# A change to a kernel

A Trainium2 kernel in raw Bass. Each change is traced through the code before it is run; then its result is given, and at the end why.

## The inputs

From the reference program:

~~~python
D_MODEL = 1024
BATCH = 1
SEQ = 256
DEPTH = 2
MEM_LEN = 256
HEAD_DIM = 64
EPS = 1e-6
A_WIDTH = D_MODEL // 2
A_HEADS = A_WIDTH // HEAD_DIM
MOBA_BLOCK = 256
MOBA_TOPK = 3
MOBA_QCHUNK = 64
B_HEADS = 4
B_VW = D_MODEL // 4
B_DV = B_VW // B_HEADS
B_DK = B_DV // 2
B_KW = B_HEADS * B_DK
GATE_RANK = 16
GATE_TEMP = 16.0
GLA_CHUNK = 64
M_WIDTH = D_MODEL // 4
M_HEADS = 4
M_DH = M_WIDTH // M_HEADS
IN_SPLITS = (A_WIDTH, A_WIDTH, A_WIDTH, A_WIDTH,
             B_KW, B_KW, B_VW, B_VW, GATE_RANK,
             M_WIDTH, M_WIDTH)
IN_PROJ = sum(IN_SPLITS)
DEPTH_2 = 1
HG_HEADS = 8
HG_KDIM = 128
HG_VDIM = 128
HG_CHUNK = 64
HG_WIDTH_K = HG_HEADS * HG_KDIM
HG_WIDTH_V = HG_HEADS * HG_VDIM
MLA_HEADS = 8
MLA_Q_RANK = 384
MLA_KV_RANK = 256
MLA_NOPE = 128
MLA_ROPE = 64
MLA_VDIM = 128
MLA_QK_DIM = MLA_NOPE + MLA_ROPE
ROPE_THETA = 10000.0
Q_BLOCK = 128
N_BRANCH = 2
IN_COLS = sum(IN_SPLITS_2)
N_GROUPS = 8
EXPERTS_PER_GROUP = 8
TOP_K_IN_GROUP = 2
EXPERT_FF = 512
def setup_inputs(seed=0):
    out = dict(first_inputs(seed))
    for name, value in second_inputs(seed + 1).items():
        if name != "x":
            out[name + "_2"] = value
    return out
def setup_inputs(seed=0):
    import zlib
    import numpy as np
    out = dict(_drawn_inputs(seed))
    spreads = {}
    factors = {'g_pre': 4.266,
     'g_q_moba': 3.509,
     'g_k_moba': 7.122,
     'g_gla_out': 5.162,
     'g_mem': 8.0,
     'g_q_mem': 8.0,
     'g_k_mem': 7.326,
     'attn_norm_w_2': 3.013,
     'hg_out_norm_w_2': 21.8,
     'mla_q_norm_w_2': 8.0,
     'mla_kv_norm_w_2': 8.0,
     'router_group_b_2': 32.232,
     'router_expert_b_2': 46.352,
     'final_norm_w_2': 8.084,
     'hg_lower_bound_2': 4.0,
     'ffn_norm_w_2': 8.0,
     'router_group_w_2': 4.666,
     'router_expert_w_2': 4.92,
     'expert_w1_2': 4.604,
     'expert_w3_2': 4.298,
     'expert_w2_2': 4.328}
    for name, (base, spread) in spreads.items():
        noise = np.random.default_rng([zlib.crc32(name.encode()), seed]).standard_normal(out[name].shape)
        drawn = base * np.exp(spread * noise) if base else spread * noise
        out[name] = __import__('jax').numpy.asarray(drawn.astype(out[name].dtype))
    for name, factor in factors.items():
        out[name] = (out[name] * factor).astype(out[name].dtype)
    return out
~~~

## The kernel

This version passes the check below. Parts that the changes do not touch are left out, as marked.

~~~python
from collections import deque
from contextlib import ExitStack, nullcontext
import concourse.bass as bass
from concourse import mybir
F32 = mybir.dt.float32
I32 = mybir.dt.int32
F32R = mybir.dt.float32r
ALU = mybir.AluOpType
ACTF = mybir.ActivationFunctionType
AXX = mybir.AxisListType.X
D = 1024
NE = 64
CAP = 32
EPS = 1e-6
# ... lines 15 to 30 left out
EXP_LN = "natural_log_exp_and_others"
SILU = "silu_and_others"
# ... lines 33 to 50 left out
class Book:
    def __init__(self):
        self.value, self.count, self.dry = {}, {}, True
    def mark(self, sem, *names):
        n = self.count[sem.name] = self.count.get(sem.name, 0) + 1
        self.newest = (sem, n)
        for k in names:
            if self.dry:
                assert k not in self.value, k
                self.value[k] = (sem, n)
            else:
                assert self.value[k] == (sem, n), k
        return sem
    def also(self, *name):
        if self.dry:
            assert name not in self.value, name
            self.value[name] = self.newest
    def at(self, *name):
        return (None, 0) if self.dry else self.value[name]
    def ever(self, *name):
        return (None, 0) if self.dry else self.value.get(name, (None, 0))
# ... lines 72 to 75 left out
        self.e, self.met = e, {}
    def wait_ge(self, sem, value):
        if sem is not None and self.met.get(sem.name, 0) < value:
            self.met[sem.name] = value
            self.e.wait_ge(sem, value)
class Nothing:
    def then_inc(self, sem, by):
        return self
# ... lines 84 to 88 left out
    def value_load(self, ap):
        return 0
    def If(self, what):
        return nullcontext()
# ... lines 93 to 142 left out
def order_of_work(uses):
    P = Plan()
    add, get, put = P.add, P.get, P.put
# ... lines 146 to 156 left out
    last = len(uses) - 2
# ... lines 158 to 217 left out
        B = get()
# ... lines 219 to 264 left out
    def heads(l, what, bs):
# ... lines 266 to 274 left out
        def turned(t):
# ... lines 276 to 434 left out
        B = get()
        add("spread", B)
        put(B)
    def group(half):
# ... lines 439 to 446 left out
        for t in range(2):
# ... lines 448 to 452 left out
            def turned(t=t):
# ... lines 454 to 474 left out
    def compressed(what, n):
# ... lines 476 to 487 left out
        def turned(t):
# ... lines 489 to 497 left out
    def up_projections():
# ... lines 499 to 501 left out
        for half in range(2):
# ... lines 503 to 511 left out
            for t in range(2):
# ... lines 513 to 516 left out
                def turned(t=t, nt=nt, half=half):
# ... lines 518 to 593 left out
        live, before = [], None
# ... lines 595 to 651 left out
    def ends():
# ... lines 653 to 667 left out
        def turned():
            if len(P.pool) < 2:
                return False
            A, B = get(), get()
# ... lines 672 to 682 left out
        A, B = get(), get()
# ... lines 684 to 693 left out
def program(nc, A, out, cap=CAP):
    with ExitStack() as ctx:
        def sem(n):
            return ctx.enter_context(nc.semaphore(n))
# ... lines 698 to 702 left out
        flagi = ctx.enter_context(nc.sbuf_tensor("flagi", [1, 1], I32))
        posi = ctx.enter_context(nc.sbuf_tensor("posi", [128, 2], I32))
        def mem(kb, cols):
            a = int(kb * 256)
            return arena[:, a:a + cols]
        banks = [ctx.enter_context(nc.psum_tensor(f"ps{i}", [128, 512], F32)) for i in range(8)]
        def ps(B):
            return banks[B[0]]
        slots = [mem(16 * i, 4096) for i in range(7)]
# ... lines 712 to 719 left out
        xk = oG
        done_ = oG
# ... lines 722 to 773 left out
        fw = cst[:, 128:1152]
# ... lines 775 to 777 left out
        CT = [mem(176 + i, 256) for i in range(2)]
        H1s, H3s = mem(178, 512), mem(180, 512)
        hid = [mem(182, 128), mem(182.5, 128)]
        sil = [mem(183, 128), mem(183.5, 128)]
        Ys = mem(184, 1024)
# ... lines 783 to 786 left out
        cov = mem(197.5, 128).rearrange("p (t e) -> p t e", t=2)
# ... lines 788 to 801 left out
        SS = {n: sm(2) for n in (0, "mem", 1, 2, "cq", "ckv")}
# ... lines 803 to 809 left out
        guess = {what: (sm(n), sm(n)) for what, n in (("row", 2), ("heads", 16), ("gla", 4), ("hg", 4), ("c", 2))}
        sm_at[0] = 0
        SS[3], SS["end"] = sm(2), sm(2)
        guess["late"] = sm(2), sm(2)
# ... lines 814 to 822 left out
        s_cst, s_x, s_mem, s_pk = sem("s_cst"), sem("s_xl"), sem("s_ml"), sem("s_pk")
        s_first = [sem("s_first0"), sem("s_first1")]
        s_lb, s_wr, s_fw, s_out = sem("s_lb"), sem("s_wr"), sem("s_fw"), sem("s_out")
        s_gu = [sem("s_gu0"), sem("s_gu1")]
        s_w = [sem(f"s_w{i}") for i in range(7)]
        f_w = [sem(f"f_w{i}") for i in range(3)]
        s_last = [sem("s_last0"), sem("s_last1")]
        pe_mult, pe_turn, pe_full, pe_prob, pe_lin = (sem(n) for n in ("pe_mult", "pe_turn", "pe_full", "pe_prob", "pe_lin"))
        pe_moe, pe_x = sem("pe_moe"), sem("pe_x")
        act_hi, act_turned, act_out, act_norm, act_prob, act_lin = (
            sem(n) for n in ("act_hi", "act_turned", "act_out", "act_norm", "act_prob", "act_lin"))
        act_moe = sem("act_moe")
# ... lines 835 to 842 stand in the diff
        mark, at, ever = book.mark, book.at, book.ever
        NU = len(uses)
        def slot_of(u):
            s = 6 if u == NU - 1 else u % 2
            return slots[s][:, 0:uses[u][2] * uses[u][3]].rearrange("p (k n) -> p k n", k=uses[u][2])
        def landed(u, k=0):
            if u == 0:
# ... lines 850 to 855 left out
        def expert_slot(m):
            k = 8 if m % 3 < 2 else 4
            return slots[RING[m % 7]].rearrange("p (k n) -> p k n", k=k)
# ... lines 859 to 867 left out
        def turned(n, k2):
# ... lines 869 to 882 left out
        def in_runs(ap, n):
            return ap.rearrange("p (c k) -> p c k", k=n)
# ... lines 885 to 900 left out
        acc = [[banks[0], banks[1]], [banks[2], banks[3]]]
        B4, B5, B6, B7 = banks[4:8]
        FIRST = (0, 2, 4, 6, 1, 3, 5, 7)
        first_banks = banks[0], banks[1], banks[2], B7
        def tensor(e):
            w = Waits(e)
            def room(B):
                b, n = B
                w.wait_ge(*ever("outA", b, n - 1))
                w.wait_ge(*ever("outV", b, n - 1))
# ... lines 911 to 914 left out
            for kind, *s in plan.steps:
                if kind == "mult":
# ... lines 917 to 921 left out
                    for j, (t, c0, n, B, o) in enumerate(jobs):
                        if first and o == 0:
                            room(B)
                        last = j == len(jobs) - 1 or jobs[j + 1][3] != B
# ... lines 926 to 1106 left out
                elif kind == "qn":
                    u, half, h, B = s
                    W = slot_of(u)
# ... lines 1110 to 1119 left out
                elif kind == "qp":
                    u, half, t, nt, B = s
                    W = slot_of(u)
# ... lines 1123 to 1127 left out
                elif kind == "kn":
                    u, h, B = s
                    W = slot_of(u)
# ... lines 1131 to 1140 left out
                elif kind == "mla v":
                    u, t, half, B = s
                    W = slot_of(u)
# ... lines 1144 to 1200 left out
                elif kind == "turn x":
# ... lines 1202 to 1205 left out
                    for t in range(2):
                        w.wait_ge(*at("new x", 2, k0 // 4, t))
                        for k in range(4):
                            i = e.transpose(ps((A_, B)[k // 2])[:, k % 2 * 256 + t * 128:k % 2 * 256 + t * 128 + 128],
                                            xk[:, t, (k0 + k) * 128:(k0 + k) * 128 + 128], ident)
# ... lines 1211 to 1223 left out
                elif kind == "end":
                    book.also("end", s[0], "pe")
# ... lines 1226 to 1230 left out
            def scales(g):
                B = banks[3][:, 0:256] if g == 0 else B7[:, 256:512]
# ... lines 1233 to 1239 left out
            def gather(g, n, k):
                B = first_banks[n % 4][:, 0:256] if g == 0 else B7[:, 256:512]
                for half in range(2):
                    for t in range(2):
                        w.wait_ge(*at("glo", half, t))
                if g == 0:
                    w.wait_ge(*at("ranks out"))
                    if n >= 4:
                        w.wait_ge(*at("x", 0, FIRST[n - 4]))
                else:
                    w.wait_ge(*(at("x", g, k - 1) if k else at("r", g)))
                    w.wait_ge(*ever("ct", 8 * (g - 1) + k))
                for t in range(2):
                    w.wait_ge(*at("oh", "g", g, t))
                    for o in (ghi, glo):
                        i = e.matmul(B, o[:, t, k * 128:k * 128 + 128], OH[:, t].rearrange("p e s -> p (e s)"),
                                     start=t == 0 and o is ghi, stop=t == 1 and o is glo)
                i.then_inc(mark(pe_x, ("in x", g, k)), 1)
            def up(ex, which):
                q = ex % 8 * 32
                B = (B4, B5)[which]
                m = 3 * ex + which
                Wn, Xs = expert_slot(m), XS[ex // 8 % 2]
                w.wait_ge(*expert_landed(m))
                if ex:
                    w.wait_ge(*at("ys", ex - 1, which))
                for i in range(2):
                    for j in range(4):
                        k = 2 * j + i
                        w.wait_ge(*at("x", ex // 8, k))
                        o = e.matmul(B[32 * j:32 * j + 32, :], Xs[:, k, q:q + 32], Wn[:, k, :], start=i == 0, stop=i == 1)
                o.then_inc(mark(pe_moe, ("up", ex, which), ("expert", m)), 1)
            def combine(ex, h):
                w.wait_ge(*at("ct", ex))
                w.wait_ge(*at("ys", ex, h))
                for t in range(2):
                    i = e.matmul(acc[t][h][:, :], CT[ex % 2][:, t * 128:t * 128 + 128], Ys[:, h * 512:h * 512 + 512],
# ... lines 1277 to 1284 stand in the diff
                w.wait_ge(*at("hid", ex))
                w.wait_ge(*((s_last[h], 16) if ex == NE - 1 else expert_landed(m)))
                w.wait_ge(*at("h", ex, h))
                for j in range(4):
                    i = e.matmul(B[32 * j:32 * j + 32, :], hid[ex % 2][:, 32 * j:32 * j + 32], W2[:, j, h * 512:h * 512 + 512],
                                 start=True, stop=True)
# ... lines 1291 to 1321 stand in the diff
                    w.wait_ge(*at("hid", 0))
# ... lines 1323 to 1347 stand in the diff
                        if n:
                            w.wait_ge(fv_hid, n)
                        W = slots[i].rearrange("p (k n) -> p k n", k=8)
                        for k in range(8):
                            o = e.matmul(B[:, :], hT[:, k, t * 128:t * 128 + 128], W[:, k, :], start=k == 0, stop=k == 7)
                    o.then_inc(fp_up, 1)
                    w.wait_ge(fv_hid, n + 1)
                    if n:
                        w.wait_ge(fv_turned, n)
                    for j in range(4):
# ... lines 1358 to 1384 stand in the diff
            def use(want):
                if want != table[0]:
                    table[0] = want
                    e.preload_act_table_set(want)
            def run(o, i, f, scale=1.0, **more):
                if f in TABLES:
                    use(TABLES[f])
                return e.activation(o, i, f, scale=scale, **more)
            def copy(o, i, scale=1.0):
                return e.activation(o, i, ACTF.Copy, scale=scale)
            def phase(n):
                for q in ("pe", "act", "dve"):
                    w.wait_ge(*at("end", n, q))
            def root(what, width, *key):
                ms, r0 = (o[:, 0:width] for o in guess[what])
                use(EXP_LN)
                w.wait_ge(*at("ms", *key))
                run(r0, ms, ACTF.Ln).then_inc(mark(act_norm), 1)
                w.wait_ge(*book.newest)
                run(r0, r0, ACTF.Exp, scale=-0.5).then_inc(mark(act_norm, ("r0", *key)), 1)
            def squared(B, sq, heads, dim, *key):
                w.wait_ge(*ever("F", sq[0], sq[1], sq[2] - 1))
                w.wait_ge(*ever("FA", sq[0], sq[1], sq[2] - 1))
# ... lines 1408 to 1411 left out
                run(o, i, ACTF.Square).then_inc(mark(act_norm, ("squared", *key)), 1)
            for kind, *s in plan.steps:
                if kind == "stats sum":
                    n, = s
                    if n in (0, "mem"):
                        w.wait_ge(*((s_x, 16) if n == 0 else (s_mem, 16)))
                        run(oG[:, 0, :], (x if n == 0 else memx)[:, 0, :], ACTF.Square, accum_out=SS[n][:, 0:1]).then_inc(
# ... lines 1419 to 1421 left out
                elif kind == "turn":
# ... lines 1423 to 1425 left out
                    _, gain, hi, lo = turned(n, k2)
# ... lines 1427 to 1433 left out
                    if gain is None:
                        o = copy(hi, i)
                    else:
                        copy(hi[:, 0, :], i[:, 0, :], scale=gain[:, 0:1])
                        o = copy(hi[:, 1, :], i[:, 1, :], scale=gain[:, 1:2])
# ... lines 1439 to 1459 left out
                elif kind == "decay log":
# ... lines 1461 to 1465 left out
                    w.wait_ge(*ever("F", *sq[1][0:2], sq[1][2] - 1))
                    run(az, z, ACTF.Abs).then_inc(mark(act_norm), 1)
# ... lines 1468 to 1485 left out
                            copy(mv_[l][:, t, :], ps(bs[t])[:, 256:512], scale=SS["mem"][:, t:t + 1]).then_inc(
                                mark(act_out, ("V", "mem", l, t)), 1)
# ... lines 1488 to 1514 left out
                elif kind == "turn k":
# ... lines 1516 to 1521 left out
                    copy(dst[:, :, t * 128:t * 128 + 128], ps(B)[:, 0:n * 128].rearrange("p (j s) -> p j s", j=n),
                         scale=g8[what, l] if (what, l) in g8 else p(gain)).then_inc(mark(act_turned, ("qkT", what, l, t), ("outA", *B)), 1)
# ... lines 1524 to 1537 left out
                    src = ps(B) if a[0] == "mem" else place(a, i, "S")[0]
# ... lines 1539 to 1548 left out
                elif kind in ("gla exp", "hg exp"):
                    if kind == "gla exp":
                        l, t, DX, B, E = s
                        scale = 1.0 / 16.0
                    else:
                        g, t, h4, B, E = s
                        scale = 1.0
# ... lines 1556 to 1614 left out
                elif kind == "residual":
                    l, half, bs = s
                    cs = slice(half * 512, half * 512 + 512)
                    for t in range(2):
                        w.wait_ge(*at("new x", l, half, t))
                        run(ntb[t] if l == 2 else oG[:, t, cs], (xk if l == 2 else x)[:, t, cs], ACTF.Square,
                            accum_out=squares[:, 2 * half + t:2 * half + t + 1]).then_inc(
# ... lines 1622 to 1648 left out
                elif kind == "spread":
                    B, = s
                    w.wait_ge(*at("in", *B))
                    copy(spread, ps(B)[:, 0:256]).then_inc(mark(act_out, ("spread",), ("outA", *B)), 1)
# ... lines 1653 to 1658 left out
                elif kind == "i out":
                    half, bs = s
                    w.wait_ge(*at("r2", 2))
                    for t in range(2):
                        w.wait_ge(*at("in", *bs[t]))
                        copy(v[:, t, half * 512:half * 512 + 512], ps(bs[t])[:, :], scale=R2[2][:, t:t + 1]).then_inc(
# ... lines 1665 to 1673 left out
                elif kind == "c sq":
                    what, bs, sq = s
                    n = 384 if what == "cq" else 256
                    for t in range(2):
                        w.wait_ge(*at("in", *bs[t]))
                        w.wait_ge(*ever("F", *sq[t][0:2], sq[t][2] - 1))
                        w.wait_ge(*ever("FA", *sq[t][0:2], sq[t][2] - 1))
                        run(sqb[sq[t][1]][:, 0:n], ps(bs[t])[:, 0:n], ACTF.Square, accum_out=SS[what][:, t:t + 1]).then_inc(
# ... lines 1682 to 1684 left out
                elif kind == "turn ckv":
# ... lines 1686 to 1688 left out
                    copy(kpT[:, t * 128:t * 128 + 128], ps(B)[:, 256:384]).then_inc(
                        mark(act_turned, ("kp", t), ("outA", *B)), 1)
                elif kind == "qn":
# ... lines 1692 to 1695 left out
                    copy(qnT[:, half * 4 + h:half * 4 + h + 2, :].rearrange("p h s -> p (h s)"), ps(B)[:, :],
                         scale=192.0 ** -0.5).then_inc(mark(act_out, ("qn", half * 4 + h), ("outA", *B)), 1)
                elif kind == "turn qp":
                    half, t, nt, B = s
                    w.wait_ge(*at("in", *B))
                    copy(qpT[:, half * 2:half * 2 + 2, t * 128:t * 128 + 128],
                         ps(B)[:, 0:256].rearrange("p (j s) -> p j s", j=2), scale=192.0 ** -0.5).then_inc(
                        mark(act_turned, ("qp", half, t), ("outA", *B)), 1)
                elif kind == "kn":
                    u, h, B = s
                    w.wait_ge(*at("in", *B))
                    copy(knT[:, h:h + 2, :].rearrange("p h s -> p (h s)"), ps(B)[:, :]).then_inc(
                        mark(act_out, ("kn", h), ("outA", *B)), 1)
                elif kind == "mla v":
                    u, t, half, B = s
                    w.wait_ge(*at("in", *B))
                    copy(V[:, t, half * 512:half * 512 + 512], ps(B)[:, :]).then_inc(
                        mark(act_out, ("V", "mla", t, half), ("outA", *B)), 1)
                elif kind == "hg gate":
                    half, bs, sq = s
                    use(SILU)
                    for t in range(2):
                        w.wait_ge(*ever("F", *sq[t][0:2], sq[t][2] - 1))
                        w.wait_ge(*at("in", *bs[t]))
                        run(sqb[sq[t][1]], ps(bs[t])[:, :], ACTF.Silu, scale=SS[2][:, t:t + 1]).then_inc(
                            mark(act_out, ("hg silu", half, t), ("outA", *bs[t])), 1)
                elif kind == "gate out":
                    name, half, bs = s
                    use(SIGMOID)
                    phase("mixers")
                    for t in range(2):
                        w.wait_ge(*at("in", *bs[t]))
                        run((sa if name == "sa" else sb_)[:, t, half * 512:half * 512 + 512], ps(bs[t])[:, :],
                            ACTF.Sigmoid, scale=SS[2][:, t:t + 1]).then_inc(mark(act_out, (name, t, half), ("outA", *bs[t])), 1)
                elif kind == "table":
                    use(EXP_LN)
                elif kind == "end":
                    book.also("end", s[0], "act")
            w.wait_ge(*at("gx"))
# ... lines 1735 to 1777 stand in the diff
                    accum_out=ends[:, 2 * h + t:2 * h + t + 1]).then_inc(mark(act_norm, ("end squares", t, h)), 1)
            root("late", 2, "row", "end")
# ... lines 1780 to 1785 stand in the diff
                return e.tensor_copy(o, i)
            def tt(o, a, b, op):
                return e.tensor_tensor(o, a, b, op)
            def ts(o, a, s1, s2, op0, op1=None):
                if s2 is None:
                    return e.tensor_scalar(o, a, s1, None, op0)
                return e.tensor_scalar(o, a, s1, s2, op0, op1)
            def stt(o, a, s1, b, op0, op1):
                return e.scalar_tensor_tensor(out=o, in0=a, scalar=s1, in1=b, op0=op0, op1=op1)
            def total(o, i, op, negate=False):
                return e.tensor_reduce(o, i, AXX, op, negate=negate)
            def phase(n):
                for q in ("pe", "act", "dve"):
                    w.wait_ge(*at("end", n, q))
            def mean(what, ss, n, *key, eps=None):
                width = ss.shape[1]
                ms = guess[what][0][:, 0:width]
                if eps is None:
                    o = ts(ms, ss, 1.0 / n, EPS, ALU.mult, ALU.add)
                else:
                    each = width // eps.shape[1]
                    for t in range(eps.shape[1]):
                        part = slice(t * each, t * each + each)
                        o = ts(ms[:, part], ss[:, part], 1.0 / n, eps[:, t:t + 1], ALU.mult, ALU.add)
                o.then_inc(mark(dve_norm, ("ms", *key)), 1)
            def rsqrt(what, ss, *key):
                ms, r0 = (o[:, 0:ss.shape[1]] for o in guess[what])
                w.wait_ge(*at("r0", *key))
                tt(ss, r0, r0, ALU.mult).then_inc(mark(dve_norm), 1)
                w.wait_ge(*book.newest)
                tt(ss, ss, ms, ALU.mult).then_inc(mark(dve_norm), 1)
                w.wait_ge(*book.newest)
                ts(ss, ss, -0.5, 1.5, ALU.mult, ALU.add).then_inc(mark(dve_norm), 1)
                w.wait_ge(*book.newest)
                tt(ss, ss, r0, ALU.mult).then_inc(mark(dve_norm, ("rstd", *key)), 1)
                w.wait_ge(*book.newest)
            def summed(ss, sq, heads, dim, *key):
                w.wait_ge(*at("squared", *key))
                total(ss, sqb[sq[1]][:, 0:heads * dim].rearrange("p (h d) -> p h d", h=heads), ALU.add).then_inc(
# ... lines 1825 to 1828 left out
            def rotate(src, dst, nh, t, *names, factor=None):
# ... lines 1830 to 1833 left out
                def times(o, a, b):
                    if factor is None:
                        return tt(o, a, b, ALU.mult)
                    return stt(o, a, factor, b, ALU.mult, ALU.mult)
# ... lines 1838 to 1849 left out
            def low(half, t):
# ... lines 1851 to 1854 left out
                tt(glo[:, t, cs], xk[:, t, cs], ghi[:, t, cs].bitcast(F32), ALU.subtract).then_inc(
                    mark(dve_route, ("glo", half, t)), 1)
            for kind, *s in plan.steps:
# ... lines 1858 to 1862 left out
                elif kind == "stats sum":
                    n, = s
                    ss = SS[n]
# ... lines 1866 to 1940 left out
                elif kind == "heads sum":
                    l, what, sq = s
                    n, rows = HEADWISE[what][0], "mem" if what == "mk" else l
                    ss = SS[what]
# ... lines 1945 to 1948 left out
                elif kind == "heads norm":
                    l, what, bs, nt = s
                    n, width = HEADWISE[what]
                    ss = SS[what]
# ... lines 1953 to 2060 left out
                elif kind == "gla norm":
                    l, t, O = s
                    ss, o = SS["gla"][t], oG[:, t, 512:768]
# ... lines 2064 to 2074 left out
                elif kind == "hg norm":
                    g, t, O = s
                    ss = SS["hg"][t]
# ... lines 2078 to 2195 left out
                elif kind == "c norm":
                    what, bs, nt = s
                    n, ss = 384 if what == "cq" else 256, SS[what]
# ... lines 2199 to 2273 left out
            ts(ohg, before_g, 0.5, None, ALU.is_lt).then_inc(mark(dve_route), 1)
# ... lines 2275 to 2289 left out
            stt(rk, banks[6][:, 0:128].rearrange("p (t e) -> p t e", t=2), 1.0, Sel, ALU.add, ALU.mult).then_inc(
                mark(dve_route, ("ranks out",)), 1)
            w.wait_ge(*book.newest)
            def onehots(g):
                w.wait_ge(*ever("in x", g - 1, 7))
# ... lines 2295 to 2297 left out
            def scales(g):
                B = banks[3][:, 0:256] if g == 0 else B7[:, 256:512]
                w.wait_ge(*at("in r", g))
                copy(R, B).then_inc(mark(dve_moe, ("r", g)), 1)
            def weighted(g):
                for t in range(2):
                    w.wait_ge(*at("oh", "g", g, t))
                w.wait_ge(*at("cw"))
                w.wait_ge(*ever("in ct", 8 * g - 1))
                for t in range(2):
                    for j in range(4):
                        o = tt(OC[:, t, :, j, :], OH[:, t].bitcast(F32), bc(Cw[:, t, 8 * g:8 * g + 8], 2, CAP), ALU.mult)
                o.then_inc(mark(dve_moe, ("oc", g)), 1)
            def gathered(g, n, k):
                B = first_banks[n % 4][:, 0:256] if g == 0 else B7[:, 256:512]
                w.wait_ge(*at("r", g))
                w.wait_ge(*at("in x", g, k))
                if g >= 2:
                    w.wait_ge(*at("up", 8 * g - 9, 1))
                stt(XS[g % 2][:, k, :], B, p("gffn")[:, k:k + 1], R, ALU.mult, ALU.mult).then_inc(mark(dve_moe, ("x", g, k)), 1)
            onehots(0)
            scales(0)
            for n, k in enumerate(FIRST):
                gathered(0, n, k)
            ts(s8, before_e, 1.5, None, ALU.is_lt).then_inc(mark(dve_route), 1)
# ... lines 2323 to 2348 left out
            tt(Cw.rearrange("p t (g e) -> p t g e", g=8), bc(ohg, 3, 8), bc(c8, 2, 8), ALU.mult).then_inc(
                mark(dve_route, ("cw",)), 1)
            ts(cov, rk, float(cap), None, ALU.is_gt).then_inc(mark(dve_route), 1)
            w.wait_ge(*book.newest)
            tt(cov, cov, Cw, ALU.mult).then_inc(mark(dve_route), 1)
            w.wait_ge(*book.newest)
            for t in range(2):
# ... lines 2356 to 2377 stand in the diff
                    total(fl[0:1, 0:1], B6[0:1, 0:128], ALU.max).then_inc(mark(dve_moe, ("worst out",)), 1)
                    w.wait_ge(*book.newest)
# ... lines 2380 to 2428 stand in the diff
            w.wait_ge(s_fw, 16)
# ... lines 2430 to 2437 stand in the diff
            e.tensor_tensor_reduce(dump[3], x[:, 1, 512:1024], x[:, 1, 512:1024], 1.0, 0.0, ALU.mult, ALU.add,
                                   ends[:, 3:4]).then_inc(mark(dve_norm, ("end squares", 1, 1)), 1)
            for t, h in ((0, 0), (1, 0), (0, 1), (1, 1)):
                w.wait_ge(*at("end squares", t, h))
            tt(SS["end"], ends[:, 0:2], ends[:, 2:4], ALU.add).then_inc(mark(dve_norm), 1)
            w.wait_ge(*book.newest)
            mean("late", SS["end"], D, "row", "end")
            weigh(1)
            rsqrt("late", SS["end"], "row", "end")
# ... lines 2447 to 2452 stand in the diff
                for q in ("pe", "act", "dve"):
                    w.wait_ge(*at("end", n, q))
            def weights(u):
                if u == 0:
                    for h in range(2):
                        e.dma_start(slot_of(u)[:, 4 * h:4 * h + 4, :], uses[u][1][:, 4 * h:4 * h + 4, :]).then_inc(s_first[h], 16)
                    return
# ... lines 2460 to 2464 left out
            def expert(m):
                ex, which = divmod(m, 3)
                src = A[("expert_w1_2", "expert_w3_2", "expert_w2_2")[which]][0, ex]
# ... lines 2468 to 2476 left out
                if m == 3 * NE - 1:
# ... lines 2478 to 2482 left out
            e.dma_start(x, A["x"].rearrange("a (t p) d -> p (a t) d", p=128)).then_inc(s_x, 16)
            e.dma_start(cst[:, 0:128], A["cst"][:, 0:128]).then_inc(s_pk, 16)
            e.dma_start(pk, A["pk"]).then_inc(s_pk, 16)
            weights(0)
            e.dma_start(cst[:, 128:NCS], A["cst"][:, 128:NCS]).then_inc(s_cst, 16)
            e.dma_start(posi[:, :], A["pos"]).then_inc(s_cst, 16)
            weights(1)
            e.dma_start(memx, A["mem"].rearrange("a (t p) d -> p (a t) d", p=128)).then_inc(s_mem, 16)
            for l in range(2):
                e.dma_start(wgu[0:16, l * 128:l * 128 + 128], A["w_gate_up"][l]).then_inc(s_gu[l], 16)
            for u in (*range(2, NU - 2), NU - 1, NU - 2):
                if u == 22:
                    w.wait_ge(*at("fin", ("moba", 1), 7))
                    e.dma_start(lb, A["hg_lower_bound_2"].partition_broadcast(128)).then_inc(s_lb, 16)
                weights(u)
            e.dma_start(Wr[:, :, 0:8], A["router_group_w_2"][0].rearrange("(p k) e -> p k e", k=8)).then_inc(s_wr, 16)
            e.dma_start(Wr[:, :, 8:72], A["router_expert_w_2"][0].rearrange("(p k) e -> p k e", k=8)).then_inc(s_wr, 16)
# ... lines 2500 to 2523 stand in the diff
        book.again()
        block = ctx.enter_context(nc.Block())
        block.tensor(tensor)
        block.scalar(scalar)
        block.vector(vector)
        block.sync(sync)
def constants():
# ... lines 2531 to 2560 left out
    put("eps", EPS)
# ... lines 2562 to 2607 left out
~~~

## The check

Each version is built for the chip and then run in the instruction-level simulator with its race detector on. The run must end, and the outputs must be finite and agree with the reference within bounds. A version can fail by a data race, a semaphore race, a deadlock, NaN or inf, wrong values, a read of memory that it has not written, or a refusal by the build. The simulator fills memory that was never written with NaN and refuses most reads of bytes that still belong to an earlier tile.

## Change 1, to the kernel above

~~~diff
--- before.py
+++ after.py
@@ -835,8 +835,9 @@
         dve_lo, dve_turned, dve_out, dve_norm, dve_prob, dve_lin = (
             sem(n) for n in ("dve_lo", "dve_turned", "dve_out", "dve_norm", "dve_prob", "dve_lin"))
         dve_route, dve_moe = sem("dve_route"), sem("dve_moe")
-        fp_up, fp_turn, fp_down, fa_silu, fv_hid, fv_turned, fv_sum = (
-            sem(n) for n in ("fp_up", "fp_turn", "fp_down", "fa_silu", "fv_hid", "fv_turned", "fv_sum"))
+        fp_up, fp_turn, fp_down, fa_silu, fa_norm, fv_hid, fv_turned, fv_sum, fv_norm, fv_out, f_out = (
+            sem(n) for n in ("fp_up", "fp_turn", "fp_down", "fa_silu", "fa_norm", "fv_hid", "fv_turned", "fv_sum", "fv_norm",
+                             "fv_out", "f_out"))
         uses = streams(A)
         plan = order_of_work(uses)
         book = Book()
@@ -1277,8 +1278,8 @@
                                  start=ex == 0, stop=ex == NE - 1)
                     if ex == NE - 1:
                         i.then_inc(mark(pe_moe, ("sum", t, h)), 1)
-                    elif t and h:
-                        i.then_inc(mark(pe_moe, ("combined", ex)), 1)
+                    elif t:
+                        i.then_inc(mark(pe_moe, ("combined", ex, h)), 1)
             def down(ex, h):
                 B, m = (B4, B5)[h], 3 * ex + 2
                 W2 = expert_slot(m)
@@ -1291,31 +1292,32 @@
                 i.then_inc(mark(pe_moe, ("y", ex, h), *([("expert", m)] if h else [])), 1)
             def turn_h(ex, h):
                 w.wait_ge(*at("h", ex, h))
-                if ex:
+                if h:
+                    w.wait_ge(*at("sil", ex))
+                elif ex:
                     w.wait_ge(*at("hid", ex - 1))
                 for j in range(4):
                     i = e.matmul(B6[:, 128 * h + 32 * j:128 * h + 32 * j + 32], (H1s, H3s)[h][:, j * 128:j * 128 + 128], c("S4"),
                                  start=True, stop=True)
-                return i
+                i.then_inc(mark(pe_moe, ("h turned", ex, h)), 1)
             def turn_c(ex):
                 g = ex // 8
                 w.wait_ge(*at("oc", g))
                 if ex:
                     w.wait_ge(*at("ct", ex - 1))
-                if g and ex % 8 == 0:
-                    w.wait_ge(*at("x", g, 7))
+                if g < 7:
+                    w.wait_ge(*at("x", g + 1, ex % 8))
                 for t in range(2):
                     i = e.transpose(B7[:, t * 128:t * 128 + 128], OC[:, t, ex % 8].rearrange("p j s -> p (j s)"), ident)
                 i.then_inc(mark(pe_moe, ("in ct", ex)), 1)
             scales(0)
             for n, k in enumerate(FIRST):
                 gather(0, n, k)
-            for ex in range(NE - 1):
+            for ex in range(NE):
                 g = ex // 8
                 up(ex, 0)
                 if ex:
                     combine(ex - 1, 0)
-                    combine(ex - 1, 1)
                 up(ex, 1)
                 if ex == 1:
                     w.wait_ge(*at("mxr"))
@@ -1323,25 +1325,29 @@
                     e.transpose(B6[0:1, 0:128], mxr, ident).then_inc(mark(pe_moe, ("worst",)), 1)
                     w.wait_ge(*at("worst out"))
                 turn_h(ex, 0)
-                turn_h(ex, 1).then_inc(mark(pe_moe, ("h turned", ex)), 1)
-                turn_c(ex)
+                if ex:
+                    combine(ex - 1, 1)
+                turn_h(ex, 1)
                 if g < 7:
                     if ex % 8 == 0:
                         scales(g + 1)
                     gather(g + 1, 0, ex % 8)
+                else:
+                    turn_c(ex)
                 down(ex, 0)
                 down(ex, 1)
-            combine(NE - 2, 0)
-            combine(NE - 2, 1)
-            book.also("end", "moe", "pe")
+                if g < 7:
+                    turn_c(ex)
+            combine(NE - 1, 0)
+            combine(NE - 1, 1)
             w.wait_ge(*at("flag"))
             over = e.value_load(flagi[0:1, 0:1])
             with e.If(over > 0):
-                w.wait_ge(*at("end", "moe", "act"))
-                w.wait_ge(*at("end", "moe", "dve"))
+                w.wait_ge(*at("out", 1, 0))
+                w.wait_ge(*at("out", 1, 1))
                 for n in range(2 * NE):
                     ex, t = divmod(n, 2)
-                    for i, B in ((2, B4), (3, B5)):
+                    for i, B in ((0, B4), (1, B5)):
                         w.wait_ge(f_w[0], 16 * (ex + 1))
                         w.wait_ge(f_w[1], 16 * (ex + 1))
                         w.wait_ge(f_w[2], 16 * (ex + 1))
@@ -1358,27 +1364,15 @@
                         o = e.transpose(B6[:, j * 128:j * 128 + 128], H3s.rearrange("p (f j) -> p j f", j=4)[:, j, :], ident)
                     o.then_inc(fp_turn, 1)
                     w.wait_ge(fv_turned, n + 1)
-                    W = slots[5].rearrange("p (k n) -> p k n", k=4)
+                    if n:
+                        w.wait_ge(fv_sum, 2 * n)
+                    W = slots[2].rearrange("p (k n) -> p k n", k=4)
                     for h in range(2):
-                        if n or h:
-                            w.wait_ge(fv_sum, 2 * n + h)
                         for j in range(4):
-                            o = e.matmul(B7[:, :], Ys[:, j * 128:j * 128 + 128], W[:, j, h * 512:h * 512 + 512], start=j == 0,
-                                         stop=j == 3)
-                        o.then_inc(fp_down, 1)
-                w.wait_ge(fv_sum, 4 * NE)
+                            o = e.matmul(acc[0][h][:, :], Ys[:, j * 128:j * 128 + 128], W[:, j, h * 512:h * 512 + 512],
+                                         start=j == 0, stop=j == 3)
+                    o.then_inc(fp_down, 1)
             e.end_ifs()
-            w.met.clear()
-            up(NE - 1, 0)
-            turn_h(NE - 1, 0).then_inc(mark(pe_moe, ("h turned", NE - 1)), 1)
-            turn_c(NE - 1)
-            up(NE - 1, 1)
-            w.wait_ge(*at("sil", NE - 1))
-            turn_h(NE - 1, 1).then_inc(mark(pe_moe, ("last turned",)), 1)
-            down(NE - 1, 0)
-            down(NE - 1, 1)
-            combine(NE - 1, 0)
-            combine(NE - 1, 1)
         def scalar(e):
             w = Waits(e)
             table = [None]
@@ -1735,43 +1729,20 @@
             run(gx, gx, ACTF.Exp).then_inc(mark(act_moe, ("gx exp",)), 1)
             w.wait_ge(*at("es"))
             run(es, es, ACTF.Exp).then_inc(mark(act_moe, ("es exp",)), 1)
-            def silu(ex):
-                w.wait_ge(*at("h turned", ex))
+            for ex in range(NE):
+                w.wait_ge(*at("up", ex, 0))
+                w.wait_ge(*ever("h turned", ex - 1, 0))
+                copy(H1s.rearrange("p (j f) -> p j f", j=4), B4[:, :].rearrange("p (f j) -> p j f", j=4)).then_inc(
+                    mark(act_moe, ("h", ex, 0)), 1)
+                w.wait_ge(*at("h turned", ex, 0))
                 w.wait_ge(*ever("hid", ex - 2))
                 run(sil[ex % 2], B6[:, 0:128], ACTF.Silu).then_inc(mark(act_moe, ("sil", ex)), 1)
-            def first_h(ex):
-                w.wait_ge(*at("up", ex, 0))
-                w.wait_ge(*ever("h turned", ex - 1))
-                copy(H1s.rearrange("p (j f) -> p j f", j=4), B4[:, :].rearrange("p (f j) -> p j f", j=4)).then_inc(
-                    mark(act_moe, ("h", ex, 0)), 1)
-            def down(ex, h):
-                w.wait_ge(*at("y", ex, h))
-                w.wait_ge(*ever("combined", ex - 1))
-                copy(Ys[:, 512 * h:512 * h + 512], (B4, B5)[h][:, :]).then_inc(mark(act_moe, ("ys", ex, h)), 1)
-            for ex in range(NE - 1):
-                first_h(ex)
-                silu(ex)
-                down(ex, 0)
-            book.also("end", "moe", "act")
-            w.wait_ge(*at("flag"))
-            over = e.value_load(flagi[0:1, 0:1])
-            with e.If(over > 0):
-                w.wait_ge(*at("end", "moe", "pe"))
-                w.wait_ge(*at("end", "moe", "dve"))
-                for n in range(2 * NE):
-                    w.wait_ge(fp_up, n + 1)
-                    if n:
-                        w.wait_ge(fp_turn, n)
-                        w.wait_ge(fv_hid, n)
-                    e.activation(H1s, B4[:, :], ACTF.Silu, scale=SS[3][:, n % 2:n % 2 + 1]).then_inc(fa_silu, 1)
-                w.wait_ge(fv_sum, 4 * NE)
-            e.end_ifs()
-            w.met.clear()
-            first_h(NE - 1)
-            silu(NE - 1)
-            use(EXP_LN)
-            down(NE - 1, 0)
-            down(NE - 1, 1)
+                if ex == NE - 1:
+                    use(EXP_LN)
+                for h in range(1 + (ex == NE - 1)):
+                    w.wait_ge(*at("y", ex, h))
+                    w.wait_ge(*ever("combined", ex - 1, h))
+                    copy(Ys[:, 512 * h:512 * h + 512], (B4, B5)[h][:, :]).then_inc(mark(act_moe, ("ys", ex, h)), 1)
             for t, h in ((0, 0), (1, 0), (0, 1)):
                 w.wait_ge(*at("y out", t, h))
                 run(dump[t + 2 * h], x[:, t, 512 * h:512 * h + 512], ACTF.Square,
@@ -1780,6 +1751,27 @@
             w.wait_ge(*at("rstd", "row", "end"))
             for t in range(2):
                 copy(done_[:, t, 0:512], weighed[:, t, :], scale=SS["end"][:, t:t + 1]).then_inc(mark(act_out, ("out", t, 0)), 1)
+            w.wait_ge(*at("flag"))
+            over = e.value_load(flagi[0:1, 0:1])
+            with e.If(over > 0):
+                w.wait_ge(*at("out", 1, 1))
+                e.preload_act_table_set(SILU)
+                for n in range(2 * NE):
+                    w.wait_ge(fp_up, n + 1)
+                    if n:
+                        w.wait_ge(fp_turn, n)
+                        w.wait_ge(fv_hid, n)
+                    e.activation(H1s, B4[:, :], ACTF.Silu, scale=SS[3][:, n % 2:n % 2 + 1]).then_inc(fa_silu, 1)
+                e.preload_act_table_set(EXP_LN)
+                w.wait_ge(fv_sum, 4 * NE)
+                for t in range(2):
+                    e.activation(mem(188 + 4 * t, 1024), x[:, t, :], ACTF.Square, accum_out=SS["end"][:, t:t + 1]).then_inc(fa_norm, 1)
+                ms, r0 = guess["late"]
+                w.wait_ge(fv_norm, 1)
+                e.activation(r0, ms, ACTF.Ln).then_inc(fa_norm, 1)
+                w.wait_ge(fa_norm, 3)
+                e.activation(r0, r0, ACTF.Exp, scale=-0.5).then_inc(fa_norm, 1)
+            e.end_ifs()
         def vector(e):
             w = Waits(e)
             def copy(o, i):
@@ -2356,22 +2348,12 @@
                 o = ts(cov[:, t, :], cov[:, t, :], SS[3][:, t:t + 1], None, ALU.mult)
             o.then_inc(mark(dve_route), 1)
             weighted(0)
-            def second_h(m):
+            for m in range(NE):
+                g = m // 8
                 w.wait_ge(*at("up", m, 1))
-                w.wait_ge(*ever("h turned", m - 1))
+                w.wait_ge(*ever("h turned", m - 1, 1))
                 copy(H3s.rearrange("p (j f) -> p j f", j=4), B5[:, :].rearrange("p (f j) -> p j f", j=4)).then_inc(
                     mark(dve_moe, ("h", m, 1)), 1)
-            def hidden(m):
-                w.wait_ge(*at("sil", m))
-                w.wait_ge(*ever("y", m - 2, 1))
-                tt(hid[m % 2], sil[m % 2], B6[:, 128:256], ALU.mult).then_inc(mark(dve_moe, ("hid", m)), 1)
-            def turned_c(m):
-                w.wait_ge(*at("in ct", m))
-                w.wait_ge(*ever("combined", m - 2))
-                copy(CT[m % 2], B7[:, 0:256]).then_inc(mark(dve_moe, ("ct", m)), 1)
-            for m in range(NE - 1):
-                g = m // 8
-                second_h(m)
                 if m == 1:
                     total(mxr, rk.rearrange("p t e -> p (t e)"), ALU.max).then_inc(mark(dve_moe, ("mxr",)), 1)
                     w.wait_ge(*at("worst"))
@@ -2380,49 +2362,27 @@
                     ts(fl[0:1, 1:2], fl[0:1, 0:1], float(cap), None, ALU.is_gt).then_inc(mark(dve_moe), 1)
                     w.wait_ge(*book.newest)
                     copy(flagi[:, :], fl[0:1, 1:2]).then_inc(mark(dve_moe, ("flag",)), 1)
-                hidden(m)
-                turned_c(m)
+                w.wait_ge(*at("h turned", m, 1))
+                w.wait_ge(*at("sil", m))
+                w.wait_ge(*ever("y", m - 2, 1))
+                tt(hid[m % 2], sil[m % 2], B6[:, 128:256], ALU.mult).then_inc(mark(dve_moe, ("hid", m)), 1)
                 if g < 7:
                     if m % 8 == 0:
                         onehots(g + 1)
                         scales(g + 1)
                     gathered(g + 1, 0, m % 8)
-                    if m % 8 == 7:
-                        weighted(g + 1)
-                w.wait_ge(*at("y", m, 1))
-                w.wait_ge(*ever("combined", m - 1))
-                copy(Ys[:, 512:1024], B5[:, :]).then_inc(mark(dve_moe, ("ys", m, 1)), 1)
-            book.also("end", "moe", "dve")
-            def natural(t, h):
-                return xk[:, t, :].rearrange("p (k c) -> p c k", k=8)[:, 64 * h:64 * h + 64, :]
-            w.wait_ge(*at("flag"))
-            over = e.value_load(flagi[0:1, 0:1])
-            with e.If(over > 0):
-                w.wait_ge(*at("end", "moe", "pe"))
-                w.wait_ge(*at("end", "moe", "act"))
-                for n in range(2 * NE):
-                    m, t = divmod(n, 2)
-                    w.wait_ge(fp_up, n + 1)
-                    w.wait_ge(fa_silu, n + 1)
-                    if n:
-                        w.wait_ge(fp_turn, n)
-                    stt(H3s, B5[:, :], cov[:, t, m:m + 1], H1s, ALU.mult, ALU.mult).then_inc(fv_hid, 1)
-                    w.wait_ge(fp_turn, n + 1)
-                    if n:
-                        w.wait_ge(fp_down, 2 * n)
-                    copy(Ys[:, 0:512], B6[:, :]).then_inc(fv_turned, 1)
-                    for h in range(2):
-                        w.wait_ge(fp_down, 2 * n + h + 1)
-                        if n or h:
-                            w.wait_ge(fv_sum, 2 * n + h)
-                        tt(natural(t, h), natural(t, h), in_runs(B7[:, :], 8), ALU.add).then_inc(fv_sum, 1)
-                w.wait_ge(fv_sum, 4 * NE)
-            e.end_ifs()
-            w.met.clear()
-            turned_c(NE - 1)
-            second_h(NE - 1)
-            w.wait_ge(*at("last turned"))
-            hidden(NE - 1)
+                    w.wait_ge(*at("y", m, 1))
+                    w.wait_ge(*ever("combined", m - 1, 1))
+                    copy(Ys[:, 512:1024], B5[:, :]).then_inc(mark(dve_moe, ("ys", m, 1)), 1)
+                w.wait_ge(*at("in ct", m))
+                w.wait_ge(*ever("combined", m - 2, 1))
+                copy(CT[m % 2], B7[:, 0:256]).then_inc(mark(dve_moe, ("ct", m)), 1)
+                if g < 7 and m % 8 == 7:
+                    weighted(g + 1)
+                if g == 7 and m < NE - 1:
+                    w.wait_ge(*at("y", m, 1))
+                    w.wait_ge(*ever("combined", m - 1, 1))
+                    copy(Ys[:, 512:1024], B5[:, :]).then_inc(mark(dve_moe, ("ys", m, 1)), 1)
             def weigh(t):
                 w.wait_ge(*at("y out", t, 0))
                 tt(weighed[:, t, :], x[:, t, 0:512], fw[:, 0:512], ALU.mult).then_inc(mark(dve_norm), 1)
@@ -2430,8 +2390,9 @@
             for h in range(2):
                 for t in range(2):
                     w.wait_ge(*at("sum", t, h))
-                    tt(in_runs(x[:, t, h * 512:h * 512 + 512], 8), natural(t, h), in_runs(acc[t][h][:, :], 8), ALU.add).then_inc(
-                        mark(dve_moe, ("y out", t, h)), 1)
+                    tt(in_runs(x[:, t, h * 512:h * 512 + 512], 8),
+                       xk[:, t, :].rearrange("p (k c) -> p c k", k=8)[:, 64 * h:64 * h + 64, :],
+                       in_runs(acc[t][h][:, :], 8), ALU.add).then_inc(mark(dve_moe, ("y out", t, h)), 1)
                 if h == 0:
                     weigh(0)
             w.wait_ge(*at("y out", 1, 1))
@@ -2447,6 +2408,44 @@
             for t in range(2):
                 stt(done_[:, t, 512:1024], x[:, t, 512:1024], SS["end"][:, t:t + 1], fw[:, 512:1024], ALU.mult, ALU.mult).then_inc(
                     mark(dve_norm, ("out", t, 1)), 1)
+            w.wait_ge(*at("flag"))
+            over = e.value_load(flagi[0:1, 0:1])
+            with e.If(over > 0):
+                w.wait_ge(*at("out", 1, 0))
+                for n in range(2 * NE):
+                    m, t = divmod(n, 2)
+                    w.wait_ge(fp_up, n + 1)
+                    w.wait_ge(fa_silu, n + 1)
+                    if n:
+                        w.wait_ge(fp_turn, n)
+                    stt(H3s, B5[:, :], cov[:, t, m:m + 1], H1s, ALU.mult, ALU.mult).then_inc(fv_hid, 1)
+                    w.wait_ge(fp_turn, n + 1)
+                    if n:
+                        w.wait_ge(fp_down, n)
+                    copy(Ys[:, 0:512], B6[:, :]).then_inc(fv_turned, 1)
+                    w.wait_ge(fp_down, n + 1)
+                    if n:
+                        w.wait_ge(fv_sum, 2 * n)
+                    for h in range(2):
+                        o = x[:, t, h * 512:h * 512 + 512]
+                        tt(o, o, acc[0][h][:, :], ALU.add).then_inc(fv_sum, 1)
+                ms, r0 = guess["late"]
+                ss = SS["end"]
+                w.wait_ge(fa_norm, 2)
+                ts(ms, ss, 1.0 / D, EPS, ALU.mult, ALU.add).then_inc(fv_norm, 1)
+                w.wait_ge(fa_norm, 4)
+                tt(ss, r0, r0, ALU.mult).then_inc(fv_norm, 1)
+                w.wait_ge(fv_norm, 2)
+                tt(ss, ss, ms, ALU.mult).then_inc(fv_norm, 1)
+                w.wait_ge(fv_norm, 3)
+                ts(ss, ss, -0.5, 1.5, ALU.mult, ALU.add).then_inc(fv_norm, 1)
+                w.wait_ge(fv_norm, 4)
+                tt(ss, ss, r0, ALU.mult).then_inc(fv_norm, 1)
+                w.wait_ge(fv_norm, 5)
+                w.wait_ge(s_out, 64)
+                for t in range(2):
+                    stt(done_[:, t, :], x[:, t, :], ss[:, t:t + 1], fw, ALU.mult, ALU.mult).then_inc(fv_out, 1)
+            e.end_ifs()
         def sync(e):
             w = Waits(e)
             def phase(n):
@@ -2500,24 +2499,26 @@
             e.dma_start(fw, A["final_norm_w_2"].partition_broadcast(128)).then_inc(s_fw, 16)
             for m in range(3 * NE):
                 expert(m)
-            w.wait_ge(*at("flag"))
-            over = e.value_load(flagi[0:1, 0:1])
-            with e.If(over > 0):
-                for q in ("pe", "act", "dve"):
-                    w.wait_ge(*at("end", "moe", q))
-                for ex in range(NE):
-                    if ex:
-                        w.wait_ge(fp_down, 4 * ex)
-                    for i, (name, k) in enumerate((("expert_w1_2", 8), ("expert_w3_2", 8), ("expert_w2_2", 4))):
-                        e.dma_start(slots[(2, 3, 5)[i]].rearrange("p (k n) -> p k n", k=k),
-                                    A[name][0, ex].rearrange("(p k) n -> p k n", k=k)).then_inc(f_w[i], 16)
-            e.end_ifs()
-            w.met.clear()
             for t in range(2):
                 for h in range(2):
                     cs = slice(h * 512, h * 512 + 512)
                     w.wait_ge(*at("out", t, h))
                     e.dma_start(out[0, t * 128:t * 128 + 128, cs], done_[:, t, cs]).then_inc(s_out, 16)
+            w.wait_ge(*at("flag"))
+            over = e.value_load(flagi[0:1, 0:1])
+            with e.If(over > 0):
+                w.wait_ge(s_out, 64)
+                for ex in range(NE):
+                    if ex:
+                        w.wait_ge(fp_down, 2 * ex)
+                    for i, (name, k) in enumerate((("expert_w1_2", 8), ("expert_w3_2", 8), ("expert_w2_2", 4))):
+                        e.dma_start(slots[i].rearrange("p (k n) -> p k n", k=k),
+                                    A[name][0, ex].rearrange("(p k) n -> p k n", k=k)).then_inc(f_w[i], 16)
+                for t in range(2):
+                    w.wait_ge(fv_out, t + 1)
+                    e.dma_start(out[0, t * 128:t * 128 + 128, :], done_[:, t, :]).then_inc(f_out, 16)
+                w.wait_ge(f_out, 32)
+            e.end_ifs()
             w.wait_ge(s_out, 64)
         for engine in (tensor, scalar, vector, sync):
             engine(Nothing())
~~~

### Trace

1. The diff, hunk by hunk.
- Semaphores: `fa_norm`, `fv_norm`, `fv_out` and `f_out` are added.
- `combine`: the mark becomes `("combined", ex, h)`, one per half, on `pe_moe`.
- `turn_h`: half 1 now waits on `sil`, half 0 on `hid` of `ex - 1`; each half marks `("h turned", ex, h)`. Bank B6.
- `turn_c`: waits on `("x", g + 1, ex % 8)` for g < 7. Bank B7 columns 0:256.
- Tensor main loop: runs over all NE = 64 experts. `combine(ex-1, 1)` moves between the two `turn_h` calls; `turn_c` moves after both `down` calls when g < 7. `end moe` names go.
- Tensor overflow path: slots 0, 1, 2, banks `acc[0][h]`, one `fp_down` per n.
- Scalar loop: merged into one loop over NE, with the overflow branch moved to the end and a second norm added there.
- Vector loop: order becomes h, hid, gather work, Ys, ct for g < 7. `natural` is inlined and the overflow branch moved to the end.
- Sync: output DMAs come first, then the overflow branch with its own output.

2. B4 in the first trip. `up(0, 0)` writes B4 and marks `up`. Scalar waits `at("up", ex, 0)` and copies B4 to H1s. Later `down(0, 0)` waits `at("h", ex, h)` before writing B4, scalar waits `at("y", ex, 0)` and copies to Ys, and `up(1, 0)` waits `at("ys", ex - 1, which)`. The chain closes for B4. B5 has the same chain through vector: `("h", m, 1)`, `("y", m, 1)`, `("ys", m, 1)`.

3. B6. Can PE write B6 half 1 while scalar reads half 0, a bank collision? `turn_h(ex, 1)` waits `at("sil", ex)`, which scalar marks on its B6 read. Then `hid` reads 128:256 after `h turned` of half 1, and the next `turn_h(ex+1, 0)` waits `at("hid", ex - 1)`, that is hid(ex). At ex = 1 the `worst` transpose into B6 sits before `turn_h(1, 0)`. Its wait `at("hid", 0)` is printed, and PE waits `at("worst out")` after it. B6 closes.

4. H1s and H3s reuse. Scalar's copy waits `ever("h turned", ex - 1, 0)` and vector's waits `ever("h turned", m - 1, 1)`; each names the half that reads that buffer. `hid[m % 2]` waits `ever("y", m - 2, 1)`. `sil[ex % 2]` waits `ever("hid", ex - 2)`. These close.

5. Ys reuse. Scalar writes columns 0:512 after `combined(ex - 1, 0)`, vector writes 512:1024 after `combined(ex - 1, 1)`; `combine(ex, h)` reads only half h. On PE, combine(ex-1, 0) and combine(ex-1, 1) both precede `down(ex, ...)`, so those waits are reachable. The final expert marks `("sum", t, h)` instead, and no `combined(63, h)` is asked for. In the last trip scalar does both Ys halves through `range(1 + (ex == NE - 1))`, and vector excludes itself with `m < NE - 1`. Closed.

6. B7 is shared by `turn_c` (0:256) and `gather`/`scales` (256:512). Does the moved `turn_c` agree with the waits in `gather`? The new PE order for g < 7 is: `turn_h(ex, 1)`; `scales(g + 1)` when ex % 8 == 0; `gather(g + 1, 0, ex % 8)`; `down(ex, 0)`; `down(ex, 1)`; `turn_c(ex)`.
`gather` is not touched by any hunk, and for nonzero group it prints:
`w.wait_ge(*(at("x", g, k - 1) if k else at("r", g)))`
`w.wait_ge(*ever("ct", 8 * (g - 1) + k))`.

7. By hand at ex = 0: the call is `gather(1, 0, 0)`, so the second wait is for `("ct", 8 * 0 + 0)` = ct(0). In a middle trip, ex = 19, g = 2: the call is `gather(3, 0, 3)`, and the wait is for ct(8·2 + 3) = ct(19). In general it asks for ct(ex) of the same expert. In the old order `turn_c(ex)` came before `gather`, so this was the right guard: vector must have emptied B7 0:256 before PE writes B7 256:512. In the new order it is asked before PE has issued `turn_c(ex)`.

8. Who marks ct(0)? Only vector: `copy(CT[m % 2], B7[:, 0:256]).then_inc(mark(dve_moe, ("ct", m)), 1)`, after `w.wait_ge(*at("in ct", m))`. `("in ct", 0)` is marked only by the last transpose in `turn_c(0)` on PE, which stands after the gather and both downs. PE therefore waits on vector, and vector on a later PE instruction.

9. Could `ever` return no wait? In the dry pass it gives `(None, 0)`, which emits nothing because `Nothing()` is in use. In the real pass it reads `self.value.get(name, ...)`, and ct(0) was recorded in the dry pass, since vector's loop marks `("ct", m)` for every m. So it returns `(dve_moe, n)`.

10. Could `Waits` skip it because `met` for `dve_moe` is already at n? Vector's marks in trip 0 run h(0,1), hid(0), whatever `onehots(1)` marks, r(1), x(1,0), ys(0,1), ct(0). PE has by then waited at most for r(1), which precedes ct(0) on the same semaphore, so the value is larger and the wait is emitted. Counting by increments gives no escape: vector cannot pass `at("in x", 1, 0)` inside `gathered(1, 0, 0)` either, since that mark is on the final matmul of the blocked `gather`. Vector stops before x(1,0), ys(0,1) and ct(0), so `dve_moe` cannot reach n.

11. Does any other engine release it? ct is marked by vector alone, and scalar in trip 0 blocks at `at("y", 0, 0)`, which is on PE's `down(0, 0)` behind the gather. Sync's output DMAs need `("out", t, h)`, which lie beyond all experts. The cycle is closed: PE at ct(0), vector at in x(1,0); scalar is stuck behind PE at y(0,0). PE's reordering covers only weight loads pulled ahead of in-flight matmuls; the Trainium skill says matmuls start and complete in program order, so `turn_c(0)` cannot overtake the wait.

12. Does `turn_c`'s own new wait matter? It asks `at("x", g + 1, ex % 8)`, vector's drain of the gather, so the intended direction is gather, drain, turn. That is consistent with the new order and opposite to the wait still in `gather`.

13. Remaining places, briefly. No printed line still asks for `("end", "moe", ...)`, `("last turned",)` or two-part `h turned`/`combined` names, so no missing key shows; left-out lines cannot be checked. New operands in the overflow branches include vector and scalar accesses to SBUF and PSUM with F32 data, and PE writes to 512-column banks, which is within one bank. Whether the branch is taken depends on `flag`, which vector marks at m = 1; that is never reached.

14. Before the stop at expert 0, can a race come first? The accesses up to that point include `up`, `turn_h` and `scales(1)`. B4, B5 and B6 were closed above. `scales(1)` writes B7 after `up(0, ...)` waited `at("x", 0, k)` for all k, which covers the first group's B7 reads; the left-out body of `scales` need not be relied on for that.

15. Weighing: the one finding is certain on every schedule and arises at the first expert, before any overflow branch or output. The forecast is a hang: PE waits for ct(0), whose producer needs a transpose that PE issues later.

Verdict before the run: it deadlocks (chance of passing: 3 in 100).

### Result

The version deadlocked.

~~~text
DeadlockException: Deadlock detected!
simulate(): machine quiescent with 53 timeline(s) still parked — deadlock:
  core 0 I-12789: parked on SemWait { wait: SyncWait { sync_type: semaphore, id: 129, ant_name: Some("pe_moe"), wait_mode: sem_ge_imm, wait_value: Some(5), wait_reg: None }, receive_overhead_ns: 8 }
  core 0 I-15758: parked on SemWait { wait: SyncWait { sync_type: semaphore, id: 130, ant_name: Some("pe_x"), wait_mode: sem_ge_imm, wait_value: Some(11), wait_reg: None }, receive_overhead_ns: 7 }
[cut]
~~~

## Trying a fix

Steps 6 to 11 found it. By their order, `pe_moe` 5 is scalar's wait for `y` of (0, 0), and `pe_x` 11 likely vector's for `in x` of (1, 0). The message is cut before PE's ct(0) wait. `gather` must ask for ct of the previous expert.

~~~diff
--- before.py
+++ after.py
@@ -1250,5 +1250,5 @@
                 else:
                     w.wait_ge(*(at("x", g, k - 1) if k else at("r", g)))
-                    w.wait_ge(*ever("ct", 8 * (g - 1) + k))
+                    w.wait_ge(*ever("ct", 8 * (g - 1) + k - 1))
                 for t in range(2):
                     w.wait_ge(*at("oh", "g", g, t))
~~~

At expert 0 the key ct(-1) is absent, so `ever` emits nothing. Later gathers wait for the drain of the preceding `turn_c`, which `combine(ex - 1, 0)` has also awaited, so B7 stays guarded and the cycle opens. The left-out body of `scales` may carry a similar ct wait; the count of 11 suggests that it does not block. The first deadlock may also hide faults in the rewritten tail. Chance of passing: 80 in 100.

The patched version failed with a semaphore race.

~~~text
SemaphoreRace: The program ends on core 0 but no engine of the core is ordered after these semaphore increments. Wait for each on core 0 before the program ends (a plain Pool drain also waits for Pool's own DMAs):
  semaphore $109 s_out: SP (I-18328) (incremented it to 16), SP (I-18330) (incremented it to 32), SP (I-18332) (incremented it to 48), SP (I-18334) (incremented it to 64)
~~~

### A second try, on top of the first

The first fault is gone: all four output DMAs were issued, and another fault that the deadlock hid now shows. The increments of `s_out` to 16, 32, 48 and 64 have no wait on the path the run took. In `sync`, `w.wait_ge(s_out, 64)` inside the If emits the wait and sets `met` to 64. `met` is kept while the instructions are built, whether or not the branch runs, so the same call after `e.end_ifs()` emits nothing. With the branch not taken, SP ends without either wait. Moving the If behind the outputs without keeping `w.met.clear()` set it off. The repair must emit the final wait on both paths. Clearing `met` after the If does so. `tensor`, `scalar` and `vector` have no wait after their own If.

~~~diff
--- before.py
+++ after.py
@@ -2520,4 +2520,5 @@
                 w.wait_ge(f_out, 32)
             e.end_ifs()
+            w.met.clear()
             w.wait_ge(s_out, 64)
         for engine in (tensor, scalar, vector, sync):
~~~

After the clear, SP waits for `s_out` at 64 whichever way the branch goes, and the four output DMAs supply exactly 4 times 16. On the taken path the value is already there, so no deadlock comes of it. The report named only `s_out`, and the program reached its end. What remains is a numerical mismatch or another check made after this one. Chance of passing: 93 in 100.

The patched version passed the check.

The pass bears out both patches on the simulated inputs; the version was not run on a chip. They cure the faults and give up no part of the change. The first patched run tested the index alone: it reached the program's end. That `scales` does not block was a guess at left-out lines, which that run supports. The overflow branch is likely not taken here, so its rewritten body is not proven. The second fault could also be mended by a wait for `s_out` at 64 before the If, which would cover both paths.

## Why change 1 failed

The rule that decides the deadlock, an awaited increment must not depend on the waiter's later instructions, follows from the code. Before the change `turn_c(ex)` preceded the gather, so ct(ex) could be reached. A chip would hang too: the Trainium skill on hangs lists unsatisfiable semaphore waits.

The second fault's rule: a wait left out because it was already made must have been made on every path. `met` is filled at build time; the old `w.met.clear()` after the If protected it.

The trace in hindsight. Steps 7 and 8 decided it, and step 11 closed the cycle over PE and vector. Recounts: ex = 19 gives g = 2, k = 3 and ct(19). Step 10's list of vector marks leans on the left-out body of `onehots`, but its result does not need it, since vector stops at `in x` (1, 0) before ct(0). Steps 9 and 10 asked whether the wait is emitted; the first run, in which the index alone was changed and the deadlock was gone, bears out that it was. The guard of B7 is printed: from ex = 1, `combine(ex - 1, 0)` waits for ct(ex - 1) before `scales` and `gather`, so the mended wait in the patched version adds no order. Step 13 left missing keys in left-out lines open: the patched versions were built, and `at` fails on a missing key, so only an `ever` could still drop a wait unseen. The trace overlooked the second fault: step 13 passes over the end of `sync`, where the last `s_out` wait is dropped.

To carry over. When a producer's issue is moved later on one engine, recheck every unchanged wait now issued before it, those inside helpers included: an index that named the same iteration may have to name the previous one. When a branch is moved, recheck which waits after it rely on waits recorded inside it.
